# A change to a kernel

A Trainium2 kernel in raw Bass. Each change is traced through the code before it is run; then its result is given, and at the end why.

## The inputs

From the reference program:

~~~python
D_MODEL = 1024
BATCH = 1
SEQ = 256
DEPTH = 2
CHUNK = 64
N_META = 16
Q_BLOCK = 128
N_A = DEPTH // 2
N_B = DEPTH - N_A
ALPHA = (2.0 * DEPTH) ** 0.25
BETA = (8.0 * DEPTH) ** -0.25
CONV_W = 31
N_HEADS = 8
HEAD_DIM = D_MODEL // N_HEADS // 2
V_DIM = 2 * HEAD_DIM
ROT_DIM = HEAD_DIM // 4
ROPE_THETA = 500000.0
N_GROUPS = 4
EXPERTS_PER_GROUP = 4
N_EXPERTS = N_GROUPS * EXPERTS_PER_GROUP
TOP_K = 2
D_EXPERT = D_MODEL // 2
EPS = 1e-5
kernel_name = "yoco_conformer_diffattn_hmoe_trunk"
_drawn_inputs = setup_inputs
def setup_inputs(seed: int = 0) -> dict:
    key = jax.random.key(seed)
    ks = jax.random.split(key, 32)
    f32 = jnp.float32
    def nrm(k, shape, scale):
        return jax.random.normal(k, shape, f32) * scale
    d = D_MODEL
    qkw = N_HEADS * 2 * HEAD_DIM
    vw = N_HEADS * V_DIM
    return {
        "x": nrm(ks[0], (BATCH, SEQ, d), 1.0),
        "meta_tokens": nrm(ks[1], (N_META, d), 1.0),
        "conv_w_pw1": nrm(ks[2], (N_A, d, 2 * d), d ** -0.5),
        "conv_b_pw1": nrm(ks[3], (N_A, 2 * d), 0.01),
        "conv_w_dw": nrm(ks[4], (N_A, CONV_W, d), CONV_W ** -0.5),
        "conv_b_dw": nrm(ks[5], (N_A, d), 0.01),
        "conv_ln_g": 1.0 + nrm(ks[6], (N_A, d), 0.02),
        "conv_ln_b": nrm(ks[7], (N_A, d), 0.01),
        "conv_w_pw2": nrm(ks[8], (N_A, d, d), BETA * d ** -0.5),
        "conv_b_pw2": nrm(ks[9], (N_A, d), 0.01),
        "kv_w_k": nrm(ks[10], (d, qkw), d ** -0.5),
        "kv_w_v": nrm(ks[11], (d, vw), BETA * d ** -0.5),
        "attn_w_q": nrm(ks[12], (N_B, d, qkw), d ** -0.5),
        "attn_lam_q1": nrm(ks[13], (N_B, HEAD_DIM), 0.1),
        "attn_lam_k1": nrm(ks[14], (N_B, HEAD_DIM), 0.1),
        "attn_lam_q2": nrm(ks[15], (N_B, HEAD_DIM), 0.1),
        "attn_lam_k2": nrm(ks[16], (N_B, HEAD_DIM), 0.1),
        "attn_subln_g": 1.0 + nrm(ks[17], (N_B, V_DIM), 0.02),
        "attn_w_o": nrm(ks[18], (N_B, vw, d), BETA * vw ** -0.5),
        "post_ln_g": 1.0 + nrm(ks[19], (DEPTH, 2, d), 0.02),
        "post_ln_b": nrm(ks[20], (DEPTH, 2, d), 0.01),
        "moe_w_group": nrm(ks[21], (DEPTH, d, N_GROUPS), d ** -0.5),
        "moe_b_group": nrm(ks[22], (DEPTH, N_GROUPS), 0.01),
        "moe_w_expert": nrm(ks[23], (DEPTH, d, N_EXPERTS), d ** -0.5),
        "moe_b_expert": nrm(ks[24], (DEPTH, N_EXPERTS), 0.01),
        "moe_w1": nrm(ks[25], (DEPTH, N_EXPERTS, d, D_EXPERT), d ** -0.5),
        "moe_w3": nrm(ks[26], (DEPTH, N_EXPERTS, d, D_EXPERT), d ** -0.5),
        "moe_w2": nrm(ks[27], (DEPTH, N_EXPERTS, D_EXPERT, d), BETA * D_EXPERT ** -0.5),
    }
def setup_inputs(seed=0):
    import zlib
    import numpy as np
    out = dict(_drawn_inputs(seed))
    spreads = {}
    factors = {'conv_b_pw1': 7.674,
     'conv_b_dw': 6.997,
     'conv_ln_g': 4.821,
     'conv_ln_b': 8.0,
     'conv_b_pw2': 4.125,
     'attn_lam_q1': 3.794,
     'attn_lam_k1': 5.185,
     'attn_lam_q2': 3.748,
     'attn_lam_k2': 4.821,
     'attn_subln_g': 64.912,
     'moe_b_group': 6.059,
     'moe_b_expert': 107.837}
    for name, (base, spread) in spreads.items():
        noise = np.random.default_rng([zlib.crc32(name.encode()), seed]).standard_normal(out[name].shape)
        drawn = base * np.exp(spread * noise) if base else spread * noise
        out[name] = __import__('jax').numpy.asarray(drawn.astype(out[name].dtype))
    for name, factor in factors.items():
        out[name] = (out[name] * factor).astype(out[name].dtype)
    return out
~~~

## The kernel

This version passes the check below. Parts that the changes do not touch are left out, as marked.

~~~python
import math
from contextlib import ExitStack
import numpy as np
import concourse.bass as bass
from concourse import mybir
F32 = mybir.dt.float32
I32 = mybir.dt.int32
U32 = mybir.dt.uint32
ALU = mybir.AluOpType
ACT = mybir.ActivationFunctionType
AX = mybir.AxisListType.X
P = 128
D = 1024
NC_ = D // P
SEQ = 256
META = 16
# ... lines 17 to 20 left out
HEADS = 8
# ... lines 22 to 27 left out
DEPTH = 2
ALPHA = (2.0 * DEPTH) ** 0.25
# ... lines 30 to 36 left out
TILES = [(T0 + P - 1) // P, SEQ // P]
TOKENS = [T0, SEQ]
# ... lines 39 to 47 left out
DVE_CHUNKS = 5
ROWS = 32
# ... lines 50 to 82 left out
    half = ROT // 2
# ... lines 84 to 100 left out
KEYS = [META + P, T0]
CONSTS = make_constants()
# ... lines 103 to 105 left out
def trunk(nc, a, out):
    with ExitStack() as ctx:
        def sb(name, shape, dt=F32):
            return ctx.enter_context(nc.sbuf_tensor(name, shape, dt))
        sems = {}
        def sem(name):
            if name not in sems:
                sems[name] = ctx.enter_context(nc.semaphore(name))
            return sems[name]
        ring = sb("ring", [P, RING, BRICK])
        const = sb("const", [P, CONSTS.shape[1]])
        vec = sb("vec", [P, VEC_ROWS])
        wdw = sb("wdw", [P, TAPS * NC_])
        wr = sb("wr", [P, 2, NC_, 20])
        br = sb("br", [1, 2, 20])
        lamv = sb("lamv", [P, 4, HEAD_DIM])
# ... lines 122 to 128 stand in the diff
        pos_i = sb("pos_i", [P, 2, 6], I32)
        ps = ctx.enter_context(nc.psum_tensor("ps", [P, 8, 512], F32))
        ybuf = [nc.dram_tensor(f"ybuf{l}", (MAX_ITEMS * SLOTS, D), F32, kind="Internal").ap() for l in range(2)]
        def cst(name):
            lo, hi = CONST_AT[name]
            return const[:, lo:hi]
        ident = cst("ident")
        def view(lo, *dims, rows=P):
            n = int(np.prod(dims))
            v = work[0:rows, lo:lo + n]
            if len(dims) == 2:
                v = v.rearrange("p (a b) -> p a b", b=dims[1])
            return v
        UNITS = 2 * HEADS
# ... lines 143 to 148 left out
        def output_of(n):
            return ps[:, 4 + n % 2, 3 * P:4 * P]
# ... lines 151 to 177 left out
        lnrow = view(4608, 2, D)
        def z_rows(j):
            return rows_of[0][j][:, 0, :] if j < 2 else rows_of[0][0][:, 1, :]
# ... lines 181 to 187 stand in the diff
        pdT = view(6336, 2, 3 * P)
        vtok = tok
        rstd = view(0, T0)
        std = view(T0, T0)
        o_ = 0
        def sm(n, *dims):
            nonlocal o_
            v = small[:, o_:o_ + n]
            o_ += n
            if len(dims) == 2:
                v = v.rearrange("p (a b) -> p a b", b=dims[1])
            if len(dims) == 3:
                v = v.rearrange("p (a b c) -> p a b c", b=dims[1], c=dims[2])
            return v
        lg = sm(60, 3, 20)
# ... lines 203 to 212 left out
        osum, orms = sm(16), sm(16)
        live16, live, live2 = sm(16), sm(1), sm(1)
        bn, mv, tstd, trs, centre = sm(12), sm(6, 3, 2), sm(3), sm(3), sm(3)
        lam2, lame, nlam, subg = sm(2), sm(2), sm(1), sm(1)
        mx, den, rden, r2 = sm(4, 2, 2), sm(8, 4, 2), sm(8, 4, 2), sm(2)
# ... lines 218 to 224 stand in the diff
            v = work[:, lo:lo + int(np.prod(dims))]
# ... lines 226 to 232 left out
        stream = [xT, xT[:, :, META:T0]]
        def brick(b):
            return ring[:, b % RING, :]
        PW1, PW2, E0 = 0, 4, 6
        KB = E0 + 3 * EXPERTS
        VB, QB, OB, E1 = KB + 2, KB + 4, KB + 6, KB + 8
        START = [E0, E1]
        def first_items(engine, l, turn, n, smallest=0):
# ... lines 241 to 244 left out
        def arrived(b, half, it=0):
            return sem(f"brick{b % RING}_{half}"), (b // RING + 1 + it) * 16
        block = ctx.enter_context(nc.Block())
        @block.sync
        def _(sp):
            def load_half(b, half, k, src):
# ... lines 251 to 261 stand in the diff
                    sp.wait_ge(sem("in_vec"), 16 * 10)
                for s in range(2):
                    sp.dma_start(brick(b).rearrange("p (k s n) -> p k s n", k=NC_, s=2)[:, :, s, :],
                                 pw1[:, :, s, b * 256:(b + 1) * 256]).then_inc(sem(f"brick{b}_{s}"), 16)
# ... lines 266 to 289 left out
            def hold(name, n):
                return lambda: sp.wait_ge(sem(name), n)
# ... lines 292 to 324 left out
            experts(0, [nothing] * 3 + [hold("pw1_ready", 2 * k + 2) for k in range(4)]
                    + [hold("m_ready0", 4), hold("m_ready0", 8)])
            sp.wait_ge(sem("y_late_ready"), 4)
# ... lines 328 to 343 stand in the diff
            pool.memset(tok[:, 2, :], 0.0).then_inc(sem("tok_zero"), 1)
            def fill(l):
                rest = ybuf[l][WRITTEN * SLOTS:, :].rearrange("(a p) d -> p a d", p=P)
                blocks = (MAX_ITEMS - WRITTEN) * SLOTS // P
                pool.dma_start(rest, const[:, 0:D].unsqueeze(1).broadcast_to([P, blocks, D])).then_inc(sem("y_filled"), 16)
            pool.wait_ge(sem("in_const"), 16)
# ... lines 350 to 352 left out
            def scale(l):
                T = TOKENS[l]
                pool.wait_ge(sem("rstd_ready"), l + 1)
                pool.wait_ge(sem("logits_ready"), l + 1)
                for p in range(PIECES):
# ... lines 358 to 364 stand in the diff
                pool.wait_ge(sem(f"y_stored{l}_1"), (n >> 1) * 16 + 16)
                pool.sem_inc(sem("rows_stored"), 1)
                pool.wait_ge(sem("pos_ready"), l + 1)
                for j in range(TILES[l]):
                    rows = min(P, TOKENS[l] - j * P)
                    for c in range(2):
# ... lines 371 to 374 left out
                        ).then_inc(sem(f"rows{j}{c}"), 16)
                pool.wait_ge(sem(f"xT_ready{l}"), n + 1)
# ... lines 377 to 390 stand in the diff
                                            tok[0:rows, j, (4 * q + c) * P:(4 * q + c + 1) * P], ident[0:rows, 0:rows])
# ... lines 392 to 419 left out
            def keep_warm(bank, n):
                for _ in range(n):
                    pe.matmul(ps[:, bank, :], ident, const[:, 0:512], start=True, stop=True)
# ... lines 423 to 434 left out
                last.then_inc(sem("router_offset"), 1)
# ... lines 436 to 469 left out
            def project_and_norm(l, b0, src, ready):
                T = TOKENS[l]
                w = brick(b0).rearrange("p (k n) -> p k n", k=NC_)
                for k in range(NC_):
                    ready(k)
                    if k % 4 == 0:
                        pe.wait_ge(*arrived(b0, k // 4))
                    for c in range(4):
                        last = pe.matmul(ps[:, c, 0:T], w[:, k, c * P:(c + 1) * P], src[:, k, 0:T],
                                         start=(k == 0), stop=(k == NC_ - 1))
                        if k == NC_ - 1:
                            last.then_inc(sem(f"m_ready{l}"), 1)
                w = brick(b0 + 1).rearrange("p (k n) -> p k n", k=NC_)
                for half in range(2):
                    pe.wait_ge(*arrived(b0 + 1, half))
                for c in range(4, NC_):
                    if m_bank(c) < 4:
                        pe.wait_ge(sem(f"r_ready{l}"), m_bank(c) + 1)
                    for k in range(NC_):
                        last = pe.matmul(ps[:, m_bank(c), 0:T], w[:, k, (c - 4) * P:(c - 3) * P], src[:, k, 0:T],
                                         start=(k == 0), stop=(k == NC_ - 1))
                    last.then_inc(sem(f"m_ready{l}"), 1)
                    if c > 4:
                        add_means(1 + l, stream[l], T, {5: (0, 1, 2, 3), 6: (4,), 7: (5, 6, 7)}[c])
# ... lines 494 to 506 left out
            def post_norm_and_route(l):
# ... lines 508 to 516 left out
                raw_logits((1, 2, 3)).then_inc(sem("logits_ready"), 1)
                pe.wait_ge(sem("logits_moved"), l + 1)
# ... lines 519 to 522 left out
                last.then_inc(sem("logits_turned"), 1)
                for j in range(n):
                    rows = min(P, T - j * P)
                    for q in range(2):
                        pe.wait_ge(sem("normed"), (1 + l) * NC_ + 4 * q + 4)
                        for c in range(4):
# ... lines 529 to 534 stand in the diff
                for i in range(n - 1):
                    last = pe.matmul(ps[:, 7, 16 * (i + 1):16 * n], cst("ones"),
                                     Asum[:, i:i + 1, :].broadcast_to([P, n - 1 - i, 16]), start=False, stop=(i == n - 2),
                                     skip_group_check=True)
                last.then_inc(sem("ranks_ready"), 1)
            def gather(l, g, first, tiles):
# ... lines 541 to 544 left out
                for j in tiles:
                    rows = min(P, TOKENS[l] - j * P)
# ... lines 547 to 597 left out
                pe.wait_ge(sem("tok_ready"), 6 if l == 0 else 10)
# ... lines 599 to 618 left out
            def conv_rounds(i, rounds):
                c = DVE_CHUNKS + i
                for n in rounds:
                    taps = range(4 * n, min(4 * n + 4, TAPS))
                    pe.wait_ge(sem("diag_ready"), i * TAPS + taps[-1] + 1)
                    for k in taps:
                        for r in range(4):
                            rows = slice(ROWS * r, ROWS * (r + 1))
# ... lines 627 to 630 left out
            def sum_partials(i):
                pe.wait_ge(sem("partial_moved"), 2 * i + 2)
                for r in range(4):
# ... lines 634 to 639 stand in the diff
                    pe.wait_ge(sem("partial_moved"), 2)
# ... lines 641 to 657 left out
            for j in range(3):
                rows = min(P, T0 - j * P)
                pe.wait_ge(sem("z_ready0"), j + 1)
                for q in range(2):
                    for c in range(4):
# ... lines 663 to 672 stand in the diff
                    last = pe.matmul(ps[:, 4 + i, :], xT[:, k, j * P:(j + 1) * P], w[:, k, :], start=(k == 0), stop=(k == NC_ - 1))
# ... lines 674 to 688 left out
                    pe.wait_ge(sem("kq_moved"), NC_ + c - 1)
# ... lines 690 to 695 left out
                pe.wait_ge(sem("rope_ready"), NC_ + (h + 1 if i == 0 else HEADS))
# ... lines 697 to 709 left out
                    pe.wait_ge(sem("o_squared"), n - 1)
# ... lines 711 to 714 left out
            def values(n):
                h, i = unit(n)
# ... lines 717 to 725 stand in the diff
            pe.wait_ge(sem("kq_moved"), NC_)
            scores(0)
            for u in range(UNITS + 2):
                if u + 1 < UNITS:
# ... lines 730 to 755 stand in the diff
                n = src.shape[0] * src.shape[1] // P
                act.dma_start(rows[VEC_AT[name]:VEC_AT[name] + n, :],
                              src.rearrange("l (c p) -> (l c) p", p=P)).then_inc(sem("in_vec"), 16)
            for name, src in (("post_g", a["post_ln_g"]), ("post_b", a["post_ln_b"])):
                act.dma_start(rows[VEC_AT[name]:VEC_AT[name] + 32, :],
                              src.rearrange("l s (c p) -> (l s c) p", p=P)).then_inc(sem("in_vec"), 16)
# ... lines 762 to 767 stand in the diff
                rows_ = min(P, T0 - j * P)
                act.wait_ge(sem("x_turned"), 2 * j + 1)
                move(xT[:, 0:4, j * P:j * P + rows_],
# ... lines 771 to 776 stand in the diff
            def late_inputs():
                act.dma_start(const[:, late:], a["consts"][:, late:]).then_inc(sem("in_const_late"), 16)
                for l in range(2):
                    act.dma_start(wr[:, l, :, 0:GROUPS], a["moe_w_group"][l].rearrange("(k p) n -> p k n", p=P)).then_inc(sem("in_layers"), 16)
                    act.dma_start(wr[:, l, :, GROUPS:20], a["moe_w_expert"][l].rearrange("(k p) n -> p k n", p=P)).then_inc(sem("in_layers"), 16)
                    act.dma_start(br[0:1, l, 0:GROUPS], a["moe_b_group"][l:l + 1, :]).then_inc(sem("in_layers"), 16)
# ... lines 783 to 799 left out
            last.then_inc(sem("x_scaled"), 1)
# ... lines 801 to 817 left out
            def norm(turn, src, squares, dst, T, func, gain, bias):
                for p in range(PIECES):
                    act.wait_ge(sem("centred"), PIECES * turn + p + 1)
                    act.activation(squares[:, 2 * p:2 * p + 2, 0:T], src[:, 2 * p:2 * p + 2, 0:T], ACT.Square).then_inc(sem("sq_ready"), 1)
                act.wait_ge(sem("var_ready"), turn + 1)
                act.activation(std[:, 0:T], ps[:, 5, 0:T], ACT.Sqrt, bias=cst("eps")).then_inc(sem("std_ready"), 1)
                for c in range(NC_):
                    if c % 2 == 0:
                        act.wait_ge(sem("scaled"), PIECES * turn + c // 2 + 1)
                    act.activation(dst[:, c, 0:T], src[:, c, 0:T], func, scale=gain(c),
                                   bias=bias(c)).then_inc(sem("normed"), 1)
            def post(l):
                T, n = TOKENS[l], TILES[l]
                norm(1 + l, stream[l], sq_of(l), stream[l], T, ACT.Identity,
                     lambda c: V("post_g", 16 * l + c), lambda c: V("post_b", 16 * l + c))
                for j in range(n):
                    rows_ = min(P, T - j * P)
# ... lines 835 to 840 stand in the diff
                act.activation(e2[:, 0:n], e2[:, 0:n], ACT.Exp).then_inc(sem("e2_ready"), 1)
            def mixture(l):
# ... lines 843 to 874 left out
                    item(0, 1, 0)
# ... lines 876 to 881 stand in the diff
                act.wait_ge(sem(f"xg_turned{l}"), n)
                move(xg, ps[:, 2, 0:256]).then_inc(sem(f"xg_moved{l}"), 1)
                act.wait_ge(sem(f"y_ready{l}"), n + 1)
                for q in range(2):
                    move(y_late[:, q * 256:(q + 1) * 256], ps[SLOTS * q:SLOTS * (q + 1), 1, 0:256]).then_inc(sem("y_late_ready"), 1)
                combine(l)
            def turn_back(j):
                rows_ = min(P, T0 - j * P)
                act.wait_ge(sem("z_turned"), 2 * j + 1)
                for c in range(4):
                    act.activation(xT[:, c, j * P:j * P + rows_], ps[:, sum_bank(j, 0), c * rows_:(c + 1) * rows_], ACT.Identity,
                                   scale=V("post_g", 8 + c), bias=V("post_b", 8 + c)).then_inc(sem("xT_back"), 1)
# ... lines 894 to 900 stand in the diff
                        for h in range(2):
                            cols = slice(h * 512, (h + 1) * 512)
# ... lines 903 to 907 left out
            norm(0, cv, sq, cv, T0, ACT.Silu, lambda c: V("ln_g", c), lambda c: V("ln_b", c))
# ... lines 909 to 914 stand in the diff
                    act.wait_ge(sem("rope_ready"), c - 1)
                move(raw[:, c % 2, :], ps[:, c % 4, 0:T0]).then_inc(sem("kq_moved"), 1)
            for i, (j, half) in enumerate(((0, 0), (1, 0), (0, 1), (1, 1))):
                act.wait_ge(sem("v_ready"), i + 1)
                move(vtok[:, j, half * 512:(half + 1) * 512], ps[:, 4 + i, :]).then_inc(sem("v_moved"), 1)
# ... lines 920 to 924 left out
                move(qT[:, c, :], q_bank(c)).then_inc(sem("kq_moved"), 1)
# ... lines 926 to 929 left out
            def move_probs(n):
                i, b = n // HEADS, n % 2
# ... lines 932 to 943 stand in the diff
                act.activation(otok[:, h, i * P:(i + 1) * P], output_of(n), ACT.Copy, scale=rden[:, n % 4, 0:1])
                act.activation(turned(n)[:, 0:P], output_of(n), ACT.Square, scale=rden[:, n % 4, 0:1],
                               accum_out=osum[:, n:n + 1]).then_inc(sem("o_squared"), 1)
            for u in range(UNITS):
# ... lines 948 to 955 left out
                if u >= 1:
# ... lines 957 to 982 stand in the diff
            steps = [0]
            def step(ins):
                steps[0] += 1
                ins.then_inc(sem("dve_step"), 1)
                dve.wait_ge(sem("dve_step"), steps[0])
            def begin(ins):
                steps[0] += 1
                ins.then_inc(sem("dve_step"), 1)
                return steps[0]
            def after(count):
                dve.wait_ge(sem("dve_step"), count)
# ... lines 994 to 1014 left out
                            dve.wait_ge(sem("dve_step"), first + (k - 1) * len(cs) + i + 1)
# ... lines 1016 to 1019 left out
                            ins.then_inc(sem("dve_step"), 1)
# ... lines 1021 to 1029 left out
                dve.wait_ge(sem("router_offset"), 1)
# ... lines 1031 to 1035 left out
            def norm(turn, src, T, src_sem, src_n=NC_):
                def over_chunks(t):
                    return t[:, 0:T].unsqueeze(1).broadcast_to([P, 2, T])
                dve.wait_ge(sem(src_sem), src_n)
                dve.wait_ge(sem("mean_ready"), turn + 1)
                for p in range(PIECES):
                    piece = src[:, 2 * p:2 * p + 2, 0:T]
                    dve.tensor_tensor(piece, piece, over_chunks(ps[:, MEAN_BANK[turn], :]), ALU.subtract).then_inc(sem("centred"), 1)
                if turn == 0:
                    scale_router()
                dve.wait_ge(sem("std_ready"), turn + 1)
                dve.wait_ge(sem("sq_ready"), PIECES * (turn + 1))
                if turn:
                    dve.reciprocal(rstd[:, 0:T], std[:, 0:T]).then_inc(sem("rstd_ready"), 1)
                    dve.wait_ge(sem("rstd_ready"), turn)
                    return
                step(dve.reciprocal(rstd[:, 0:T], std[:, 0:T]))
                for p in range(PIECES):
                    piece = src[:, 2 * p:2 * p + 2, 0:T]
                    dve.tensor_tensor(piece, piece, over_chunks(rstd), ALU.mult).then_inc(sem("scaled"), 1)
            def residual(l):
                T = TOKENS[l]
                dve.wait_ge(sem("x_scaled"), l + 1)
                for c in range(NC_):
                    dve.wait_ge(sem(f"m_ready{l}"), c + 1)
                    dve.tensor_tensor(stream[l][:, c, 0:T], stream[l][:, c, 0:T], ps[:, m_bank(c), 0:T], ALU.add).then_inc(sem(f"r_ready{l}"), 1)
            def last_dim(t, n, m):
                return t.unsqueeze(2).broadcast_to([P, n, m])
            def post_and_route(l):
                T, n = TOKENS[l], TILES[l]
                if l == 0:
# ... lines 1067 to 1078 stand in the diff
                    step(dve.tensor_tensor(geq[:, 0:n, :], values, last_dim(maxv[:, 0:n], n, 4), ALU.is_equal))
# ... lines 1080 to 1093 left out
                for c, oh in enumerate((oh1, oh2)):
                    step(dve.tensor_tensor(AA[:, c, 0:n, :].rearrange("p n (g e) -> p n g e", g=4),
                                           gone[:, 0:n, :].unsqueeze(3).broadcast_to([P, n, 4, 4]),
                                           oh[:, 0:n, :].unsqueeze(2).broadcast_to([P, n, 4, 4]), ALU.mult))
                dve.tensor_tensor(Asum[:, 0:n, :], AA[:, 0, 0:n, :], AA[:, 1, 0:n, :], ALU.add).then_inc(sem("picks_ready"), 1)
# ... lines 1099 to 1104 stand in the diff
                step(dve.tensor_tensor(over, nit.unsqueeze(2).broadcast_to([P, 16, FULL]),
                                       cst("full").unsqueeze(1).broadcast_to([P, 16, FULL]), ALU.is_gt))
# ... lines 1107 to 1232 left out
            def combine(l):
# ... lines 1234 to 1245 left out
                def stats(j):
# ... lines 1247 to 1250 left out
                    dve.bn_aggr(mv[0:n, j, :], bn[0:n, :]).then_inc(sem("stats_ready"), 1)
# ... lines 1252 to 1263 stand in the diff
                        dve.scalar_tensor_tensor(y[h], halves(j)[h], mean, gain[h], ALU.subtract, ALU.mult).then_inc(sem("out_gained"), 1)
                    for h in range(2):
                        dve.wait_ge(sem("out_gained"), 2 * j + h + 1)
                        dve.scalar_tensor_tensor(y[h], y[h], rs, bias[h], ALU.mult, ALU.add).then_inc(sem("out_half"), 1)
# ... lines 1268 to 1304 left out
                dve.tensor_tensor(dst, dst, partners, ALU.add).then_inc(sem("rope_ready"), 1)
            def rotate_queries(c):
                dve.wait_ge(sem("rope_ready"), NC_ + c)
                dve.wait_ge(sem("kq_moved"), NC_ + c + 1)
# ... lines 1309 to 1311 left out
                    dve.wait_ge(sem("rope_ready"), c)
                dve.wait_ge(sem("kq_moved"), c + 1)
# ... lines 1314 to 1331 left out
            def difference(n):
# ... lines 1333 to 1335 left out
                if n >= 4:
                    dve.wait_ge(sem("o_squared"), n - 3)
                step(dve.reciprocal(rden[:, d, :], den[:, d, :]))
# ... lines 1339 to 1344 stand in the diff
                if u >= 1:
# ... lines 1346 to 1362 stand in the diff
def kernel(**inputs):
# ... lines 1364 to 1374 left out
~~~

## The check

Each version is built for the chip and then run in the instruction-level simulator with its race detector on. The run must end, and the outputs must be finite and agree with the reference within bounds. A version can fail by a data race, a semaphore race, a deadlock, NaN or inf, wrong values, a read of memory that it has not written, or a refusal by the build. The simulator fills memory that was never written with NaN and refuses most reads of bytes that still belong to an earlier tile. The race detector takes semaphore waits and drains, with what follows from them, as order. Queue order serves between TensorE's matmuls and transposes, except in the row-tile case below; on another engine it does not order a compute instruction's write after an earlier compute instruction's read, whatever the distance. It also counts as data races, when nothing orders them, two engines on one PSUM bank and 32-partition quadrant, reads included; two matmuls from different row tiles of one tiling mode into one bank and quadrant; and two Pool instructions in which different Q7 cores both read or both write the same 16 partitions, the cores being counted from each operand's start partition. A wait on an engine's compute instruction covers its earlier compute instructions. Most reads of SBUF or PSUM bytes last written under another tensor's name are refused, padding included.

## Change 1, to the kernel above

~~~diff
--- before.py
+++ after.py
@@ -122,7 +122,7 @@
         tok = sb("tok", [P, 3, D])
         xT = sb("xT", [P, NC_, T0])
         work = sb("work", [P, 7104])
-        small = sb("small", [P, 744])
+        small = sb("small", [P, 804])
         tab = sb("tab", [1, 2, LIVE_GROUPS + 1], I32)
         biggest_i = sb("biggest_i", [1, 1], I32)
         qswp = sb("qswp", [P, SEQ])
@@ -181,7 +181,15 @@
         kT = view(0, HEADS, T0)
         qT = view(2176, HEADS, SEQ)
         otok = qT
-        oT = view(0, HEADS, SEQ)
+        oT = [view(4224, HEADS, P), view(0, HEADS, P)]
+        gain_rows, bias_rows = view(5248, D), view(3200, D)
+        rT = [xT[:, :, :].rearrange("p c t -> p (c t)")[:, D * j:D * (j + 1)].rearrange("p (c t) -> p c t", t=P) for j in range(2)]
+        def r_bank(j, half):
+            return ps[:, (6, 0)[j] + half, :]
+        def turned_rows(j, half):
+            return ps[:, (4, 2)[j] + half, :]
+        def raw_logits_of(j):
+            return ps[:, 4 + j, 0:20]
         raw = view(4224, 2, T0)
         swp = view(4768, T0)
         prob = view(5248, 2, 2 * T0)
@@ -218,7 +226,8 @@
         alpha_b = sm(8)
         big, bige = sm(1), sm(16)
         begun, groups6 = sm(1), sm(GROUPS_OF_TURNS)
-        assert o_ <= 744
+        router_sums, pbn, pmv, pstd, prs = sm(40, 2, 20), sm(12), sm(4, 2, 2), sm(2), sm(2)
+        assert o_ <= 804
         lgT = view(544, 3 * P)
         PROD, PROD2, PROD3, PROD4 = 990, 1300, 1600, 1900
         def prod4(lo, dims):
@@ -251,11 +260,11 @@
                 dst = brick(b).rearrange("p (k n) -> p k n", k=k)
                 r = slice(half * k // 2, (half + 1) * k // 2)
                 sp.dma_start(dst[:, r, :], src[:, r, :]).then_inc(sem(f"brick{b % RING}_{half}"), 16)
-            sp.dma_start(tok[0:META, 0, :], a["meta_tokens"]).then_inc(sem("in_x"), 16)
-            sp.dma_start(tok[META:P, 0, :], a["x"][0, 0:P - META, :]).then_inc(sem("in_x"), 16)
-            sp.dma_start(tok[:, 1, :], a["x"][0, P - META:2 * P - META, :]).then_inc(sem("in_x"), 16)
+            sp.dma_start(tok[0:META, 0, :], a["meta_tokens"]).then_inc(sem("in_x0"), 16)
+            sp.dma_start(tok[META:P, 0, :], a["x"][0, 0:P - META, :]).then_inc(sem("in_x0"), 16)
+            sp.dma_start(tok[:, 1, :], a["x"][0, P - META:2 * P - META, :]).then_inc(sem("in_x1"), 16)
             sp.wait_ge(sem("tok_zero"), 1)
-            sp.dma_start(tok[0:META, 2, :], a["x"][0, 2 * P - META:SEQ, :]).then_inc(sem("in_x"), 16)
+            sp.dma_start(tok[0:META, 2, :], a["x"][0, 2 * P - META:SEQ, :]).then_inc(sem("in_x2"), 16)
             pw1 = a["conv_w_pw1"][0].rearrange("(k p) (s n) -> p k s n", p=P, s=2)
             for b in range(4):
                 if b == 1:
@@ -328,16 +337,17 @@
             for n, (b, w) in enumerate(((KB, a["kv_w_k"]), (VB, a["kv_w_v"]), (QB, a["attn_w_q"][0]), (OB, a["attn_w_o"][0]))):
                 for half in range(2):
                     dense(b + half, w, half)
-            experts(1, [hold("m_ready1", 8)])
+            sp.wait_ge(sem("pv_ready"), UNITS)
+            sp.dma_start(gain_rows, a["post_ln_g"][1, 0:1, :].broadcast_to([P, D])).then_inc(sem("in_lnrow"), 16)
+            sp.wait_ge(sem("o_turned"), 4)
+            sp.dma_start(bias_rows, a["post_ln_b"][1, 0:1, :].broadcast_to([P, D])).then_inc(sem("in_lnrow"), 16)
+            experts(1, [hold("r_made", 4)])
             for j in range(2):
                 for h in range(2):
                     cols = slice(h * 512, (h + 1) * 512)
                     sp.wait_ge(sem("out_half"), 2 * j + h + 1)
                     sp.dma_start(out[0, j * P:(j + 1) * P, cols], rows_of[1][j][:, 0, cols]).then_inc(sem("stored"), 16)
             sp.wait_ge(sem("stored"), 64)
-        def clear_turned(pool):
-            pool.wait_ge(sem("rope_ready"), NC_)
-            pool.memset(pdT[:, :, P:3 * P], 0.0).then_inc(sem("pdT_zero"), 1)
         @block.gpsimd
         def _(pool):
             pool.memset(glu[:, :, 0:PAD], 0.0).then_inc(sem("pad_zero"), 1)
@@ -358,7 +368,8 @@
                     piece = stream[l][:, 2 * p:2 * p + 2, 0:T]
                     pool.tensor_tensor(piece, piece, rstd[:, 0:T].unsqueeze(1).broadcast_to([P, 2, T]), ALU.mult).then_inc(sem("scaled"), 1)
             for l in range(2):
-                scale(l)
+                if l == 0:
+                    scale(l)
                 pool.wait_ge(sem("tab_ready"), l + 1)
                 n = pool.value_load(tab[0:1, l, EXPERTS:EXPERTS + 1], min_val=MIN_ITEMS, max_val=MAX_ITEMS)
                 pool.wait_ge(sem(f"y_stored{l}_0"), ((n + 1) >> 1) * 16)
@@ -377,14 +388,13 @@
                 pool.sem_inc(sem("items_over"), 1)
                 pool.sem_inc(sem("rows_stored"), 1)
                 if l == 0:
-                    clear_turned(pool)
                     fill(1)
         @block.tensor
         def _(pe):
-            pe.wait_ge(sem("in_const"), 16)
-            pe.wait_ge(sem("in_x"), 64)
+            pe.wait_ge(sem("in_ident"), 16)
             for j in range(3):
                 rows = min(P, T0 - j * P)
+                pe.wait_ge(sem(f"in_x{j}"), 32 if j == 0 else 16)
                 for q in range(2):
                     for c in range(4):
                         last = pe.transpose(ps[:, 2 * j + q, c * rows:(c + 1) * rows],
@@ -529,6 +539,9 @@
                             last = pe.transpose(ps[0:rows, 2 * j + q, c * P:(c + 1) * P],
                                                 stream[l][:, 4 * q + c, j * P:j * P + rows], ident)
                         last.then_inc(sem("tok_turned"), 1)
+                route(l)
+            def route(l):
+                n = TILES[l]
                 pe.wait_ge(sem("picks_ready"), l + 1)
                 pe.matmul(ps[:, 6, 0:16 * n], cst("ones"), Asum[:, 0:n, :], start=True, stop=True).then_inc(sem("totals_ready"), 1)
                 pe.matmul(ps[:, 7, 0:16 * n], cst("before"), Asum[:, 0:n, :], start=True, stop=False, skip_group_check=True)
@@ -634,6 +647,7 @@
                     last = pe.matmul(ps[ROWS * r:ROWS * (r + 1), SUM_BANK[i], 0:T0], cst("fold"),
                                      partial[i % 2][r // 2][:, r % 2, :], start=True, stop=True, skip_group_check=True)
                 last.then_inc(sem("conv_summed"), 1)
+            pe.wait_ge(sem("in_const"), 16)
             for i in range(NC_ - DVE_CHUNKS):
                 pe.wait_ge(sem("glu_ready"), NC_ if i == 1 else DVE_CHUNKS + i + 1)
                 if i == 2:
@@ -663,10 +677,17 @@
                         last = pe.transpose(ps[:, sum_bank(j, q), c * rows:(c + 1) * rows],
                                             z_rows(j)[0:rows, (4 * q + c) * P:(4 * q + c + 1) * P], ident[0:rows, 0:rows])
                     last.then_inc(sem("z_turned"), 1)
+            def router_sums_of(l):
+                for k in range(NC_):
+                    pe.matmul(ps[:, 4, 0:20], cst("ones"), wr[:, l, k, :], start=(k == 0), stop=(k == NC_ - 1))
+                pe.matmul(ps[:, 4, 20:40], cst("ones")[0:1, :], br[0:1, l, :], start=True, stop=True).then_inc(sem("router_offset"), 1)
+            router_sums_of(1)
             pe.wait_ge(sem("xT_back"), 24)
             project(KB, xT, 0, T0, "kq_ready", "kq_moved", 0)
             for i, (j, half) in enumerate(((0, 0), (1, 0), (0, 1), (1, 1))):
                 w = brick(VB + half).rearrange("p (k n) -> p k n", k=NC_)
+                if i == 0:
+                    pe.wait_ge(sem("router_sums_moved"), 2)
                 for part in range(2):
                     pe.wait_ge(*arrived(VB + half, part))
                 for k in range(NC_):
@@ -717,9 +738,50 @@
                 pe.wait_ge(sem("pdT_ready"), n + 1)
                 chunks = (KEYS[i] + P - 1) // P
                 for j in range(chunks):
-                    last = pe.matmul(output_of(n), pdT[:, n % 2, j * P:(j + 1) * P],
-                                     vtok[:, j, h * P:(h + 1) * P], start=(j == 0), stop=(j == chunks - 1))
+                    rows = min(P, KEYS[i] - j * P)
+                    last = pe.matmul(output_of(n), pdT[0:rows, n % 2, j * P:(j + 1) * P],
+                                     vtok[0:rows, j, h * P:(h + 1) * P], start=(j == 0), stop=(j == chunks - 1))
                 last.then_inc(sem("pv_ready"), 1)
+            def turn_heads(i):
+                pe.wait_ge(sem("o_scaled"), 1 + 2 * i)
+                if i == 0:
+                    pe.wait_ge(sem("kq_moved"), NC_ + HEADS)
+                for q in range(2):
+                    for c in range(4):
+                        last = pe.transpose((q_bank_all, turned_rows)[i](i, q)[:, c * P:(c + 1) * P],
+                                            otok[:, 4 * q + c, i * P:(i + 1) * P], ident)
+                    last.then_inc(sem("o_turned"), 1)
+            def q_bank_all(i, q):
+                return ps[:, 6 + q, :]
+            def add_stream(i):
+                for k in range(NC_):
+                    pe.matmul(r_bank(i, k // 4)[:, (k % 4) * P:(k % 4 + 1) * P],
+                              xT[:, k, META + i * P:META + (i + 1) * P], cst("scaled_ident"),
+                              start=(k % 4 == 0), stop=False, skip_group_check=True)
+            def project_rows(i, half, heads):
+                w = brick(OB + half).rearrange("p (k n) -> p k n", k=NC_)
+                for k in heads:
+                    if i == 0 and k % 4 == 0:
+                        pe.wait_ge(*arrived(OB + half, k // 4))
+                    if i == 1 and half == 0 and k % 4 == 0:
+                        pe.wait_ge(sem("oT_ready"), 2 + HEADS // 4)
+                    last = pe.matmul(r_bank(i, half), oT[i][:, k, :], w[:, k, :], start=False, stop=(k == HEADS - 1),
+                                     skip_group_check=True)
+                if heads[-1] == HEADS - 1:
+                    last.then_inc(sem("r_made"), 1)
+            def turn_rows(j, half):
+                pe.wait_ge(sem("r_moved"), 2 * j + half + 1)
+                for c in range(4):
+                    last = pe.transpose(turned_rows(j, half)[:, c * P:(c + 1) * P],
+                                        tok[:, j, (4 * half + c) * P:(4 * half + c + 1) * P], ident)
+                last.then_inc(sem("tok_turned"), 1)
+            def logits_of(j, half):
+                pe.wait_ge(sem("rT_ready"), 2 if j == 0 else 3 + half)
+                for k in range(4 * half, 4 * half + 4):
+                    last = pe.matmul(raw_logits_of(j), rT[j][:, k, :], wr[:, 1, k, :], start=(k == 0), stop=(k == NC_ - 1),
+                                     skip_group_check=True)
+                if half == 1:
+                    last.then_inc(sem("logits_ready"), 1)
             LEAD = 3
             for c in range(LEAD):
                 queries(c)
@@ -730,26 +792,45 @@
                     scores(u + 1)
                 if u + LEAD < HEADS:
                     queries(u + LEAD)
+                if 6 <= u <= 10:
+                    if u == 6:
+                        pe.wait_ge(sem("kq_moved"), NC_ + HEADS - 1)
+                    keep_warm(6, 1)
+                if u == 11:
+                    turn_heads(0)
+                if u == 12:
+                    pe.wait_ge(sem("oT_ready"), 2)
+                    add_stream(0)
+                if 13 <= u <= 16:
+                    project_rows(0, 0, range(2 * (u - 13), 2 * (u - 13) + 2))
+                if 16 <= u <= 17:
+                    project_rows(0, 1, range(2 * (u - 16), 2 * (u - 16) + 2))
                 if 1 <= u <= UNITS:
                     turn_probs(u - 1)
                 if u >= 2:
                     values(u - 2)
-            keep_warm(6, 4)
-            for i in range(2):
-                pe.wait_ge(sem(f"o_scaled{i}"), 1)
-                for q in range(2):
-                    for c in range(4):
-                        last = pe.transpose(ps[:, 2 * i + q, c * P:(c + 1) * P], otok[:, 4 * q + c, i * P:(i + 1) * P], ident)
-                    last.then_inc(sem("o_turned"), 1)
-            pe.wait_ge(sem("oT_ready"), 4)
-            project_and_norm(1, OB, oT, lambda k: None)
-            post_norm_and_route(1)
+            project_rows(0, 1, range(4, HEADS))
+            turn_heads(1)
+            add_stream(1)
+            project_rows(1, 0, range(HEADS))
+            for half in range(2):
+                turn_rows(0, half)
+            project_rows(1, 1, range(4))
+            for half in range(2):
+                logits_of(0, half)
+            project_rows(1, 1, range(4, 6))
+            turn_rows(1, 0)
+            project_rows(1, 1, range(6, HEADS))
+            logits_of(1, 0)
+            turn_rows(1, 1)
+            logits_of(1, 1)
+            route(1)
             mixture(1)
             combine(1)
         @block.scalar
         def _(act):
             late = CONST_AT["late"][0]
-            act.dma_start(const[:, 0:late], a["consts"][:, 0:late]).then_inc(sem("in_const"), 16)
+            act.dma_start(const[:, 0:P], a["consts"][:, 0:P]).then_inc(sem("in_ident"), 16)
             rows = vrow[:, 0, :]
             for name, src in (("b_pw1", a["conv_b_pw1"]), ("b_dw", a["conv_b_dw"]), ("ln_g", a["conv_ln_g"]),
                               ("ln_b", a["conv_ln_b"]), ("b_pw2", a["conv_b_pw2"]), ("subln", a["attn_subln_g"])):
@@ -762,6 +843,7 @@
             taps = a["conv_w_dw"][0].rearrange("k (c p) -> (k c) p", p=P)
             act.dma_start(vrow[:, 1, :], taps[0:P, :]).then_inc(sem("in_vec"), 16)
             act.dma_start(vrow[0:120, 2, :], taps[P:P + 120, :]).then_inc(sem("in_vec"), 16)
+            act.dma_start(const[:, P:late], a["consts"][:, P:late]).then_inc(sem("in_const"), 16)
             def move(dst, src):
                 return act.activation(dst, src, ACT.Copy)
             for j in range(3):
@@ -771,6 +853,7 @@
                      ps[:, 2 * j, 0:4 * rows_].rearrange("p (c t) -> p c t", c=4)).then_inc(sem("x_moved"), 1)
             act.wait_ge(sem("vec_ready"), 2)
             act.wait_ge(sem("x_turned"), 6)
+            act.wait_ge(sem("in_const"), 16)
             def build_diags(first, last):
                 for i in range(first, last):
                     act.activation(diag(i), cst("fold"), ACT.Copy, scale=tap(i % TAPS, DVE_CHUNKS + i // TAPS)).then_inc(sem("diag_ready"), 1)
@@ -835,6 +918,9 @@
                     for half in range(2):
                         act.wait_ge(sem("tok_turned"), 6 * l + 2 * j + half + 1)
                         move(tok[0:rows_, j, half * 512:(half + 1) * 512], ps[0:rows_, 2 * j + half, :]).then_inc(sem("tok_ready"), 1)
+                weight_exps(l)
+            def weight_exps(l):
+                n = TILES[l]
                 act.wait_ge(sem("gsub_ready"), l + 1)
                 act.activation(gex[:, 0:n, :], gex[:, 0:n, :], ACT.Exp).then_inc(sem("gex_ready"), 1)
                 act.wait_ge(sem("e2_sub"), l + 1)
@@ -876,6 +962,9 @@
                 with act.Fori(m & 1, m - 1, 2) as g:
                     item(g, 0, g >> 1)
                     item(g + 1, 1, (g + 1) >> 1)
+                if l == 1:
+                    for k, name in enumerate(("post_ln_g", "post_ln_b")):
+                        act.dma_start(lnrow[:, k, :], a[name][1, 1:2, :].broadcast_to([P, D])).then_inc(sem("in_lnrow"), 16)
                 act.wait_ge(sem(f"h_ready{l}"), n + 1)
                 act.activation(hs[64:128, :], ps[0:64, 0, 0:256], ACT.Silu).then_inc(sem(f"silu_ready{l}"), 1)
                 act.wait_ge(sem(f"xg_ready{l}"), n + 1)
@@ -894,7 +983,7 @@
             def combine(l):
                 for j in range(TILES[l]):
                     rows_ = min(P, TOKENS[l] - j * P)
-                    act.wait_ge(sem("stats_ready"), 3 * l + j + 1)
+                    act.wait_ge(sem("stats_ready"), 5 * l + j + 1)
                     act.activation(tstd[0:rows_, j:j + 1], mv[0:rows_, j, 1:2], ACT.Sqrt, bias=cst("eps")[0:rows_, :]).then_inc(sem("tstd_ready"), 1)
                     if l == 0:
                         act.wait_ge(sem("trs_ready"), j + 1)
@@ -909,6 +998,9 @@
             post(0)
             mixture(0)
             turn_back(2)
+            act.wait_ge(sem("router_offset"), 2)
+            act.activation(router_sums[:, 0, :], ps[:, 4, 0:20], ACT.Copy, scale=-1.0).then_inc(sem("router_sums_moved"), 1)
+            move(router_sums[:, 1, :], ps[:, 4, 20:40]).then_inc(sem("router_sums_moved"), 1)
             for c in range(NC_):
                 act.wait_ge(sem("kq_ready"), c + 1)
                 if c >= 2:
@@ -932,12 +1024,14 @@
                 act.wait_ge(sem("pd_turned"), n + 1)
                 if n >= 2:
                     act.wait_ge(sem("pv_ready"), n - 1)
-                else:
-                    act.wait_ge(sem("pdT_zero"), 1)
                 full = KEYS[i] // P
                 move(pdT[:, b, 0:full * P], turned(n)[:, 0:full * P])
                 move(pdT[0:META, b, full * P:(full + 1) * P],
                      turned(n)[0:META, full * P:(full + 1) * P]).then_inc(sem("pdT_ready"), 1)
+            def head_roots(i):
+                act.wait_ge(sem("o_squared"), HEADS * (i + 1))
+                mine = slice(HEADS * i, HEADS * (i + 1))
+                act.activation(orms[:, mine], osum[:, mine], ACT.Sqrt, bias=cst("eps"), scale=1.0 / P).then_inc(sem("ostd_ready"), 1)
             def move_output(n):
                 h, i = unit(n)
                 act.wait_ge(sem("pv_ready"), n + 1)
@@ -957,26 +1051,40 @@
                     move_probs(u - 1)
                 if u >= 2:
                     move_output(u - 2)
+                if u == HEADS + 1:
+                    head_roots(0)
             move_probs(UNITS - 1)
             move_output(UNITS - 2)
             move_output(UNITS - 1)
-            act.wait_ge(sem("o_squared"), UNITS)
-            act.activation(orms, osum, ACT.Sqrt, bias=cst("eps"), scale=1.0 / P).then_inc(sem("ostd_ready"), 1)
-            act.wait_ge(sem("orms_ready"), 1)
-            for h in range(HEADS):
+            head_roots(1)
+            act.wait_ge(sem("orms_ready"), 2)
+            for h in range(4, HEADS):
                 last = act.activation(otok[:, h, P:], otok[:, h, P:], ACT.Copy, scale=orms[:, HEADS + h:HEADS + h + 1])
-            last.then_inc(sem("o_scaled1"), 1)
-            for q in range(2):
-                act.wait_ge(sem("o_turned"), 3 + q)
-                act.activation(oT[:, 4 * q:4 * q + 4, P:], ps[:, 2 + q, :].rearrange("p (h t) -> p h t", h=4), ACT.Copy,
-                               scale=subg).then_inc(sem("oT_ready"), 1)
-            for c in range(NC_):
-                last = act.activation(stream[1][:, c, :], stream[1][:, c, :], ACT.Copy, scale=ALPHA)
-            last.then_inc(sem("x_scaled"), 1)
-            post(1)
-            act.wait_ge(sem("tok_ready"), 10)
-            for k, name in enumerate(("post_ln_g", "post_ln_b")):
-                act.dma_start(lnrow[:, k, :], a[name][1, 1:2, :].broadcast_to([P, D])).then_inc(sem("in_lnrow"), 16)
+            last.then_inc(sem("o_scaled"), 1)
+            def move_rows(j, half):
+                act.wait_ge(sem("r_made"), 2 * j + half + 1)
+                move(tok[:, j, half * 512:(half + 1) * 512], r_bank(j, half)).then_inc(sem("r_moved"), 1)
+            def move_turned(j, half):
+                act.wait_ge(sem("tok_turned"), 6 + 2 * j + half + 1)
+                move(rT[j][:, 4 * half:4 * half + 4, :],
+                     turned_rows(j, half).rearrange("p (c t) -> p c t", c=4)).then_inc(sem("rT_ready"), 1)
+            def row_roots(j):
+                act.wait_ge(sem("stats_ready"), 4 + j)
+                act.activation(pstd[:, j:j + 1], pmv[:, j, 1:2], ACT.Sqrt, bias=cst("eps")).then_inc(sem("tstd_ready"), 1)
+            move_rows(0, 0)
+            move_rows(0, 1)
+            act.wait_ge(sem("o_turned"), 4)
+            act.activation(oT[1][:, 4:8, :], turned_rows(1, 1).rearrange("p (h t) -> p h t", h=4), ACT.Copy,
+                           scale=subg).then_inc(sem("oT_ready"), 1)
+            row_roots(0)
+            move_turned(0, 0)
+            move_turned(0, 1)
+            move_rows(1, 0)
+            move_turned(1, 0)
+            move_rows(1, 1)
+            row_roots(1)
+            move_turned(1, 1)
+            weight_exps(1)
             mixture(1)
         @block.vector
         def _(dve):
@@ -1067,12 +1175,12 @@
                     step(dve.memset(lgT[0:20, :], 0.0))
                     step(dve.memset(stacked, 0.0))
                     step(dve.tensor_copy(stacked[0:T0 - 2 * P, :], cst("scaled_ident")[0:T0 - 2 * P, 0:T0 - 2 * P]))
-                norm(1 + l, stream[l], T, f"r_ready{l}")
-                dve.wait_ge(sem("logits_ready"), l + 1)
-                dve.tensor_tensor(lgT[0:20, 0:T], ps[0:20, 6, 0:T], rstd[0:20, 0:T], ALU.mult).then_inc(sem("logits_moved"), 1)
+                    norm(1 + l, stream[l], T, f"r_ready{l}")
+                    dve.wait_ge(sem("logits_ready"), l + 1)
+                    dve.tensor_tensor(lgT[0:20, 0:T], ps[0:20, 6, 0:T], rstd[0:20, 0:T], ALU.mult).then_inc(sem("logits_moved"), 1)
+                    dve.wait_ge(sem("logits_turned"), l + 1)
+                    step(dve.tensor_copy(lg[:, 0:n, :], ps[:, 7, 64:64 + 20 * n].rearrange("p (n e) -> p n e", e=20)))
                 neg4 = cst("neg4").unsqueeze(1).broadcast_to([P, n, 4])
-                dve.wait_ge(sem("logits_turned"), l + 1)
-                step(dve.tensor_copy(lg[:, 0:n, :], ps[:, 7, 64:64 + 20 * n].rearrange("p (n e) -> p n e", e=20)))
                 G = lg[:, 0:n, 0:4]
                 def first_max(values, maxv, onehot):
                     step(dve.tensor_reduce(maxv[:, 0:n], values, AX, ALU.max))
@@ -1099,6 +1207,8 @@
                 fixed, turns = FIXED[l], cst(f"turn{l}")
                 if fixed:
                     step(dve.tensor_copy(turn_of[:, 0:fixed], turns[:, 0:fixed]))
+                if l == 1:
+                    normalise(1, 1)
                 dve.wait_ge(sem("totals_ready"), l + 1)
                 step(dve.tensor_reduce(nit, ps[:, 6, 0:16 * n].rearrange("p (n e) -> p e n", e=16), AX, ALU.add))
                 over = prod4(PROD, (1, 16, FULL))[:, 0]
@@ -1252,12 +1362,12 @@
                 def finish(j):
                     n = rows_in(j)
                     rs, mean = trs[0:n, j:j + 1], mv[0:n, j, 0:1]
-                    dve.wait_ge(sem("tstd_ready"), 3 * l + j + 1)
+                    dve.wait_ge(sem("tstd_ready"), 5 * l + j + 1)
                     step(dve.reciprocal(rs, tstd[0:n, j:j + 1]))
                     if l == 0:
                         dve.scalar_tensor_tensor(centre[0:n, j:j + 1], mean, -1.0, rs, ALU.mult, ALU.mult).then_inc(sem("trs_ready"), 1)
                         return
-                    dve.wait_ge(sem("in_lnrow"), 32)
+                    dve.wait_ge(sem("in_lnrow"), 64)
                     y = [rows_of[1][j][:, 0, h * 512:(h + 1) * 512] for h in range(2)]
                     gain, bias = ([lnrow[:, k, h * 512:(h + 1) * 512] for h in range(2)] for k in range(2))
                     for h in range(2):
@@ -1339,6 +1449,11 @@
                 step(dve.scalar_tensor_tensor(r2[:, b:b + 1], rden[:, d, 1:2], nlam, den[:, d, 0:1], ALU.mult, ALU.mult))
                 dve.scalar_tensor_tensor(prob[:, b, 0:w], prob[:, b, T0:T0 + w], r2[:, b:b + 1], prob[:, b, 0:w],
                                          ALU.mult, ALU.add).then_inc(sem("pd_ready"), 1)
+            def head_rroots(i):
+                mine = slice(HEADS * i, HEADS * (i + 1))
+                dve.wait_ge(sem("ostd_ready"), i + 1)
+                dve.reciprocal(orms[:, mine], orms[:, mine]).then_inc(sem("orms_ready"), 1)
+                dve.wait_ge(sem("orms_ready"), i + 1)
             for u in range(UNITS + 1):
                 if u < UNITS:
                     mask_and_max(u)
@@ -1346,17 +1461,53 @@
                     difference(u - 1)
                 if 3 <= u + 2 < HEADS:
                     rotate_queries(u + 2)
-            dve.wait_ge(sem("ostd_ready"), 1)
-            dve.reciprocal(orms, orms).then_inc(sem("orms_ready"), 1)
-            dve.wait_ge(sem("orms_ready"), 1)
-            dve.tensor_tensor(otok[:, :, 0:P], otok[:, :, 0:P],
-                              orms[:, 0:HEADS].unsqueeze(2).broadcast_to([P, HEADS, P]),
-                              ALU.mult).then_inc(sem("o_scaled0"), 1)
-            for q in range(2):
-                dve.wait_ge(sem("o_turned"), 1 + q)
-                dve.tensor_scalar(oT[:, 4 * q:4 * q + 4, 0:P], ps[:, q, :].rearrange("p (h t) -> p h t", h=4),
-                                  subg, None, ALU.mult).then_inc(sem("oT_ready"), 1)
-            residual(1)
+                if u == HEADS + 2:
+                    head_rroots(0)
+                    dve.tensor_tensor(otok[:, :, 0:P], otok[:, :, 0:P],
+                                      orms[:, 0:HEADS].unsqueeze(2).broadcast_to([P, HEADS, P]),
+                                      ALU.mult).then_inc(sem("o_scaled"), 1)
+                if u == HEADS + 3:
+                    for q in range(2):
+                        dve.wait_ge(sem("o_turned"), 1 + q)
+                        dve.tensor_scalar(oT[0][:, 4 * q:4 * q + 4, :], ps[:, 6 + q, :].rearrange("p (h t) -> p h t", h=4),
+                                          subg, None, ALU.mult).then_inc(sem("oT_ready"), 1)
+            head_rroots(1)
+            dve.tensor_tensor(otok[:, 0:4, P:], otok[:, 0:4, P:],
+                              orms[:, HEADS:HEADS + 4].unsqueeze(2).broadcast_to([P, 4, P]), ALU.mult).then_inc(sem("o_scaled"), 1)
+            def row_stats(j, half):
+                dve.wait_ge(sem("r_moved"), 2 * j + half + 1)
+                step(dve.bn_stats(pbn[:, 6 * half:6 * half + 6], tok[:, j, half * 512:(half + 1) * 512]))
+                if half == 1:
+                    dve.bn_aggr(pmv[:, j, :], pbn).then_inc(sem("stats_ready"), 1)
+            def row_rroots(j):
+                dve.wait_ge(sem("tstd_ready"), 4 + j)
+                step(dve.reciprocal(prs[:, j:j + 1], pstd[:, j:j + 1]))
+            def normalise(j, half):
+                cols = slice(half * 512, (half + 1) * 512)
+                y = tok[:, j, cols]
+                dve.wait_ge(sem("in_lnrow"), 32)
+                dve.wait_ge(sem("tok_turned"), 6 + 2 * j + half + 1)
+                step(dve.scalar_tensor_tensor(y, y, pmv[:, j, 0:1], gain_rows[:, cols], ALU.subtract, ALU.mult))
+                dve.scalar_tensor_tensor(y, y, prs[:, j:j + 1], bias_rows[:, cols], ALU.mult, ALU.add).then_inc(sem("tok_ready"), 1)
+            def row_logits(j):
+                dve.wait_ge(sem("logits_ready"), j + 2)
+                step(dve.scalar_tensor_tensor(lg[:, j, :], router_sums[:, 0, :], pmv[:, j, 0:1], raw_logits_of(j), ALU.mult, ALU.add))
+                step(dve.scalar_tensor_tensor(lg[:, j, :], lg[:, j, :], prs[:, j:j + 1], router_sums[:, 1, :], ALU.mult, ALU.add))
+            dve.wait_ge(sem("router_sums_moved"), 2)
+            row_stats(0, 0)
+            row_stats(0, 1)
+            dve.wait_ge(sem("o_turned"), 3)
+            dve.tensor_scalar(oT[1][:, 0:4, :], turned_rows(1, 0).rearrange("p (h t) -> p h t", h=4),
+                              subg, None, ALU.mult).then_inc(sem("oT_ready"), 1)
+            row_rroots(0)
+            normalise(0, 0)
+            row_stats(1, 0)
+            normalise(0, 1)
+            row_logits(0)
+            row_stats(1, 1)
+            row_rroots(1)
+            normalise(1, 0)
+            row_logits(1)
             post_and_route(1)
             mixture(1)
             combine(1)
~~~

### Trace

1. Hunks in the diff's order.
 - `small` grows from 744 to 804 columns.
 - New views of `work`: `oT[0]` 4224..5248, `oT[1]` 0..1024, `gain_rows` 5248..6272, `bias_rows` 3200..4224. `rT` overlays `xT`. New PSUM helpers cover banks 6/7, 0/1, 4/5 and 2/3.
 - `in_x` splits into `in_x0/1/2`.
 - Sync gets two row loads on `in_lnrow`, and `experts(1)` holds on `r_made`.
 - Pool loses `clear_turned` and `scale(1)`.
 - PE waits `in_ident` first and `in_const` later. It gains `route`, `router_sums_of`, partial-row `values` and the row-major tail.
 - Act splits the constant load at column P, adds an `in_const` wait, moves the `lnrow` loads into `mixture(1)` and gets a new tail.
 - DVE makes the layer-0 norm conditional, renumbers `stats_ready`/`tstd_ready` and gets a new tail.

2. Space: the added `sm` calls take 40+12+4+2+2 = 60, and 744+60 = 804, so the assert holds. The `work` views stay below 7104.

3. x loads: `in_x0` receives two DMAs, 32; `in_x1` and `in_x2` receive 16 each. PE waits 32, 16, 16 before j = 0, 1, 2. Each wait is the full count of its semaphore.

4. Removing `clear_turned`: were rows past the last 16 keys read from unwritten bytes? KEYS are 144 and 272. For i=0, `rows` is 128 then 16; for i=1 it is 128, 128, 16. `pdT[0:rows...]` reads exactly what `move_probs` writes (`pdT[0:META, ...]`). The dropped `pdT_zero` wait also stood after `rope_ready`, but `pd_turned` already follows DVE's probabilities, which follow the rotations. Closed.

5. Overlays in `work`. `gain_rows` covers `prob`; its DMA waits `pv_ready` 16, after every probability was turned. `bias_rows` covers `otok` heads 4 to 7 (2176+4*256 = 3200); its DMA waits `o_turned` 4, after the last transpose of `otok`. `oT[0]` covers `raw`/`swp`, finished before `rope_ready` NC_. `oT[1]` covers `kT`; its writers wait `o_turned` 3 and 4, after the last scores on PE. `lnrow` 4608..6656 covers `gain_rows`, but its loads follow act's item loop, whose inputs come from gathers behind `tok_ready` 10. All ordered.

6. Attention loop, possible deadlock. At u=9 act runs `move_output(7)`, then `head_roots(0)` with `o_squared` 8 met. At u=10 DVE waits `ostd_ready` 1 and increments `o_scaled` to 1. At u=11 PE runs `turn_heads(0)` into banks 6 and 7 and DVE drains them, `oT_ready` 2. At u=12 PE waits 2 and starts `add_stream(0)`. Warm matmuls at u=6..10 use bank 6 after 15 moves; query 7's bank comes from an omitted helper. No cycle appears.

7. Accumulation: `add_stream` has `start=(k % 4 == 0)`, one start per bank. The other three column blocks find clear bits and overwrite; all 512 columns are set before `project_rows` adds with `start=False`. This matches the Trainium skill's PSUM page on `first_mm` clearing a whole bank's bits but not its data.

8. Tail counts. `r_made` goes 1..4 in the order (0,0), (0,1), (1,0), (1,1), and `move_rows` waits the same numbers. `o_scaled` reaches 3 by two DVE increments and one by act, and PE waits 3. `oT_ready` reaches 4 by DVE and act, and PE waits 2+8//4 = 4. `stats_ready` is 3, then 4, 5, then 6, 7; combine waits 5+j+1. `logits_ready` is 1, then 2, 3; `row_logits` waits j+2. `in_lnrow` reaches 32 before the act loads can be issued.

9. Tail banks. `turned_rows(0)` in 4/5 is read by act before `rT_ready` 2, and PE waits that before `raw_logits_of(0)` enters bank 4. `turned_rows(1)` in 2/3 is reused only after `oT_ready` 4. `add_stream(1)` into 0/1 follows `pdT_ready` 16 and so the last score reads. `rT` overwrites `xT` after `tok_turned` 7, behind `add_stream(1)`. No conflict. `router_sums_of(1)` writes bank 4 before `xT_back`; the definition of `sum_bank` is omitted, so this one cannot be settled.

10. The constant load now has two DMAs: `const[:, 0:P]` raises `in_ident` and `const[:, P:late]` raises `in_const`. Who reads the first 128 columns behind `in_const` alone? PE's ident transposes wait `in_ident`; act's diagonals use `fold`. Pool is left unchanged: `pool.wait_ge(sem("in_const"), 16)`, with `fill` defined as `pool.dma_start(rest, const[:, 0:D].unsqueeze(1)...)`. That source is columns 0 to 1023, so columns 0 to 127 are included.

11. Does `in_const` imply the ident DMA landed? Between the two issues act prints only further `dma_start` calls and no wait on `in_ident`. The Trainium skill's DMA page says completion is not FIFO per issuing engine and that two DMAs through one engine are not ordered. So, likely, Pool holds no order after the write of columns 0..127.

12. Where does the first fill run? `fill(1)` is called at the end of trip l=0, far behind PE work that needed `in_ident`, so it is ordered. `fill(0)` is not in a printed line. The wait on `in_const` directly after the definition points to the three omitted lines 350 to 352, which the change leaves alone; formerly columns 0 to 127 came in the DMA that this wait names. An omitted wait could still close such a hole.

13. The later PE wait on `in_const`, before the depthwise loop: any earlier `keep_warm` would read `const[:, 0:512]` without it. Any early calls would lie in omitted lines, so only the same type of hazard is possible there.

14. Weighing: the tail's semaphore counts, overlays and banks close. The riskiest open access is Pool's fill DMA reading `const[:, 0:P]` while only `in_const` has been awaited. The ident DMA is issued first and will probably land early, so values would probably stay right and the detector would be what objects. The forecast is a data race between the ident load and the fill, with doubt resting on omitted Pool lines.

Verdict before the run: it fails with a data race (chance of passing: 40 in 100).

### Result

The version passed the check. It also gave the right result on a Trainium2 chip.

## Why change 1 passed

A near version failed with a data race:

~~~text
PsumBankConflict: PSUM bank conflict (core 0): PE WRITE(ps) and the earlier DVE READ(ps) both use PSUM bank 4, partitions 0-31, and nothing orders them: the earlier instruction is DVE instruction #647 and engine PE is only synchronized with DVE instructions through #640.
[cut]
~~~

From that version to this one:

~~~diff
--- before.py
+++ after.py
@@ -190,5 +190,5 @@
             return ps[:, (4, 2)[j] + half, :]
         def raw_logits_of(j):
-            return ps[:, 4, 20 * j:20 * j + 20]
+            return ps[:, 4 + j, 0:20]
         raw = view(4224, 2, T0)
         swp = view(4768, T0)
~~~

The tightest place is the logits tail. PE runs `logits_of(0, half)`, then later `logits_of(1, 0)`, whose only wait is `rT_ready` at 3. Act raises that, and nothing in it covers DVE's `row_logits(0)`, which reads `raw_logits_of(0)` and increments only `dve_step`. So the two can overlap.

`return ps[:, 4 + j, 0:20]` makes this harmless: tile 0 stays in bank 4 and tile 1 goes to bank 5. Bank 5's previous contents, `turned_rows(0, 1)`, were read by act's `move_turned(0, 1)`, which raises `rT_ready` to 2 before PE enters.

In the near version `ps[:, 4, 20 * j:20 * j + 20]` put both tiles in bank 4, in disjoint columns. The message reports a PE write and DVE read #647 on bank 4, partitions 0-31, with PE synchronised only through DVE #640. The pair is `logits_of(1, 0)` against `row_logits(0)`. The only line that differs is used by these two functions alone, and `logits_of(1, 1)` is ordered, because its `rT_ready` 4 follows act's `row_roots(1)` and so `row_stats(1, 1)`, which DVE runs after `row_logits(0)`. The numbers agree: the last DVE instruction that PE has waited for is the `tensor_scalar` into `oT[1]`, and the seventh DVE compute instruction after it is the first of `row_logits(0)`, as #647 is the seventh after #640.

The deciding rule is stated in the check and in the Trainium skill's PSUM page: two engines may not touch one bank and quadrant unordered, disjoint columns included. That page reports such collisions on trn2 as errors with wrong data; no chip run of the near version is shown.

The trace in hindsight. Step 14 went wrong. Step 12 rightly admitted that "`fill(0)` is not in a printed line", yet step 14 forecast a race on it. The only printed call, `fill(1)`, follows `scale(0)`, whose `rstd_ready` wait lies behind DVE and PE work that starts after `in_ident`; step 12 itself found that read ordered. The page is rightly cited in step 11, but the step's conclusion that "Pool holds no order" is wrong for the printed call: Pool's `rstd_ready` wait does give `fill(1)` that order, and no printed early Pool read of `const[:, 0:P]` stands before it. The passing run shows no such race.

Step 9 missed the real risk. Its "No conflict" is true, but on the logits it checked only "before `raw_logits_of(0)` enters bank 4". It never put `logits_of(1, 0)` beside `row_logits(0)`. Reading the `rT_ready` wait, the `step(...)` calls in `row_logits` and `ps[:, 4 + j, 0:20]` together shows that the bank choice, with no semaphore, is what separates PE from DVE.

To carry over. When a tail is split into row tiles whose matmuls run ahead of another engine's PSUM reads, check for each tile that PE either waits for the previous tile's read or writes another bank or 32-partition quadrant; disjoint columns of one bank and quadrant do not separate them.
